# A change to a kernel

A Trainium2 kernel in raw Bass. Each change is traced through the code before it is run; then its result is given, and at the end why.

## The inputs

From the reference program:

~~~python
D_MODEL = 1024
BATCH = 1
SEQ = 256
DEPTH = 2
N_MIXERS = 2
N_GLA_LAYERS = (DEPTH + 1) // 2
N_SB_LAYERS = DEPTH // 2
D_FF = 2816
EPS = 1e-6
GLA_HEADS = 4
GLA_DK = D_MODEL // 2
GLA_DV = D_MODEL
GLA_HK = GLA_DK // GLA_HEADS
GLA_HV = GLA_DV // GLA_HEADS
GLA_GATE_RANK = 16
GLA_GATE_TAU = 16.0
GLA_CHUNK = 64
GLA_IN_COLS = GLA_DK + GLA_DK + GLA_DV + GLA_DV + GLA_GATE_RANK
SB_HEADS = 16
SB_HD = D_MODEL // SB_HEADS
SB_QBLOCK = 128
SB_IN_COLS = 3 * D_MODEL
DEPTH_2 = 1
N_META = 16
NORM_EPS = 1e-6
SSM_WIDTH = D_MODEL // 2
SSM_GROUP = 16
SSM_GROUPS = SSM_WIDTH // SSM_GROUP
SSM_STATE = 64
ML_WIDTH = D_MODEL
ML_HEADS = 4
ML_HEAD_DIM = ML_WIDTH // ML_HEADS
ML_CHUNK = 64
ML_CONV = 4
ML_QKV_BLOCK = 4
PEER_HEADS = 8
PEER_NKEYS = 128
PEER_EXPERTS = PEER_NKEYS * PEER_NKEYS
PEER_TOPK = 16
PEER_QDIM = 256
PEER_HALF = PEER_QDIM // 2
PEER_TOKEN_BLOCK = 256
IN_COLS = SSM_WIDTH + 2 * ML_WIDTH + 2 * D_MODEL
_drawn_inputs = setup_inputs
def setup_inputs(seed=0):
    out = dict(first_inputs(seed))
    for name, value in second_inputs(seed + 1).items():
        if name != "x":
            out[name + "_2"] = value
    return out
def setup_inputs(seed=0):
    import zlib
    import numpy as np
    out = dict(_drawn_inputs(seed))
    spreads = {}
    factors = {'ffn2_norm': 3.636,
     'gla_o_norm': 3.187,
     'ssm_a_re_2': 64.0,
     'ssm_a_im_2': 40.656,
     'ssm_log_dt_2': 42.64,
     'ssm_b_re_2': 51.456,
     'ssm_b_im_2': 51.44,
     'ssm_c_re_2': 53.32,
     'ssm_c_im_2': 53.64,
     'ssm_w_glu_2': 10.582,
     'ssm_b_glu_2': 178.587,
     'ml_conv_b_2': 3.092,
     'ml_norm_g_2': 4.697,
     'norm2_g_2': 5.113,
     'final_norm_g_2': 21.953,
     'ml_skip_2': 3.249}
    for name, (base, spread) in spreads.items():
        noise = np.random.default_rng([zlib.crc32(name.encode()), seed]).standard_normal(out[name].shape)
        drawn = base * np.exp(spread * noise) if base else spread * noise
        out[name] = __import__('jax').numpy.asarray(drawn.astype(out[name].dtype))
    for name, factor in factors.items():
        out[name] = (out[name] * factor).astype(out[name].dtype)
    return out
~~~

## The kernel

This version passes the check below. Parts that the changes do not touch are left out, as marked.

~~~python
from contextlib import ExitStack
import numpy as np
import concourse.bass as bass
from concourse import mybir
F32 = mybir.dt.float32
BF16 = mybir.dt.bfloat16
F32R = mybir.dt.float32r
U32 = mybir.dt.uint32
ACT = mybir.ActivationFunctionType
ALU = mybir.AluOpType
AX_X = mybir.AxisListType.X
P = 128
D = 1024
DC = D // P
SEQ = 256
META = 16
# ... lines 17 to 19 left out
GLA_H, GLA_K, GLA_V, GLA_RANK, GLA_C = 4, 128, 256, 16, 64
# ... lines 21 to 37 left out
PE_H, PE_K, PE_N = 8, 16, 128
HK = PE_H * PE_K
PE_SLOTS = 8
# ... lines 41 to 81 left out
class Counted:
    def __init__(self, sem):
        self.sem, self.n = sem, 0
    def __call__(self, ins):
        self.n += 1
        return ins.then_inc(self.sem, 1)
    def settle(self, eng):
        eng.wait_ge(self.sem, self.n)
# ... lines 90 to 92 left out
    def take(self, *dims):
        n = int(np.prod(dims))
        a = self.t[:, self.at:self.at + n]
        self.at += n
        assert self.at <= self.width, self.at
        if len(dims) == 2:
            a = a.rearrange("p (a b) -> p a b", b=dims[1])
        elif len(dims) == 3:
            a = a.rearrange("p (a b c) -> p a b c", b=dims[1], c=dims[2])
        elif len(dims) == 4:
            a = a.rearrange("p (a b c d) -> p a b c d", b=dims[1], c=dims[2], d=dims[3])
        return a
# ... lines 105 to 137 left out
    hi, lo = (p.rearrange("p (c m) -> p c m", c=kc) for p in parts_of(k, n))
# ... lines 139 to 148 left out
def mm_both(k, pe, n, bank, arrives=None, leaves=None):
    hi, lo = (p.rearrange("p (c m) -> p c m", c=DC) for p in parts_of(k, n))
    halves = k.ps[:, bank, :].rearrange("p (a t) -> p a t", a=2)
# ... lines 152 to 160 left out
def refill(k, act, n, i=None):
# ... lines 162 to 170 left out
    act.activation(parts_of(k, m)[0], raw_slot(k, m), ACT.Copy).then_inc(k.hi_done, 1)
# ... lines 172 to 175 left out
def keep_warm(k, pe, count, bank=4, lo=0):
    for _ in range(count):
# ... lines 178 to 186 left out
def norm_act(k, act, r, e, x, gain, between=lambda: None, late_first=True, behind=lambda: None):
    if k.x_mode == "fed":
        for c in range(DC):
            act.wait_ge(*k.x_made[c])
            act.activation(k.xs[:, 0, c, 0:SEQ], k.x_chunk(c), ACT.Copy, scale=gain_col(k, gain, c)).then_inc(k.xh_ready, 1)
# ... lines 192 to 196 left out
    for i in range(4):
# ... lines 198 to 200 left out
        act.activation(k.sq[:, 2 * i:2 * i + 2, 0:SEQ] if i else sum_bank(k, 7), src, ACT.Square).then_inc(k.sq_ready, 1)
# ... lines 202 to 209 left out
    act.activation(k.rms[:, 0:SEQ], k.ps[:, 7, 0:SEQ], ACT.Sqrt, bias=k.eps, scale=1.0 / D).then_inc(k.rms_ready, 1)
# ... lines 211 to 214 left out
def copy_x(k, act, x):
    for h in range(2):
        act.activation(x[:, 4 * h:4 * h + 4, :], k.x_half(h), ACT.Copy).then_inc(k.x_copied, 1)
# ... lines 218 to 222 left out
        hi, lo = (p.rearrange("p (c m) -> p c m", c=DC) for p in parts_of(k, n0 + i))
# ... lines 224 to 229 left out
        hi = parts_of(k, n0 + i)[0].rearrange("p (c m) -> p c m", c=DC)
# ... lines 231 to 237 left out
def sum_squares(k, dve, r, bank=7, sq=None, t0=0, first=1, last=4):
# ... lines 239 to 291 left out
def columns_act(k, act, q):
    act.wait_ge(k.col_ss, q + 1)
    act.activation(k.rcol, k.ps[:, 5:7, 0], ACT.Sqrt, bias=k.eps, scale=1.0 / D).then_inc(k.col_rms, 1)
def columns_dve(k, dve, q, ready=None):
# ... lines 296 to 299 left out
    else:
        dve.reciprocal(k.rcol, k.rcol).then_inc(ready, 1)
# ... lines 302 to 305 left out
        k.dve_tiles += engs.count("D")
# ... lines 307 to 315 left out
def setup(k, block):
    @block.vector
    def _(dve):
        k.dve(dve.memset(k.eps, EPS))
        k.dve(dve.memset(k.eps_eps, EPS * EPS))
        k.dve(dve.memset(k.quarter, TWO_PI / 4))
        k.dve(dve.memset(k.ones, 1.0))
        k.dve(dve.memset(k.one_col, 1.0))
        k.dve(dve.memset(k.neg_ones, -1.0))
        k.dve(dve.memset(k.zero_bf, 0.0))
        k.dve(dve.memset(k.ones_row, 1.0))
    @block.gpsimd
    def _(pool):
        k.pool(pool.memset(k.ident, 1.0))
        k.pool(pool.memset(k.keep_ge, 1.0))
        k.pool(pool.memset(k.keep_gt, 1.0))
        k.pool(pool.memset(k.neg_tri, -1.0))
        k.pool(pool.memset(k.head_row, 1.0))
        k.pool(pool.memset(k.block4, 1.0))
        k.pool(pool.iota(k.iota16, pattern=[[0, 16], [1, 16]], base=0, channel_multiplier=0,
                         allow_small_or_imprecise_dtypes=True))
        k.pool.settle(pool)
        k.pool(pool.affine_select(out=k.ident, in_=k.ident, compare_op=ALU.is_equal, fill=0.0, base=0,
                                  pattern=[[1, P]], channel_multiplier=-1))
        k.pool(pool.affine_select(out=k.keep_ge, in_=k.keep_ge, compare_op=ALU.is_ge, fill=0.0, base=0,
                                  pattern=[[1, P]], channel_multiplier=-1))
        k.pool(pool.affine_select(out=k.keep_gt, in_=k.keep_gt, compare_op=ALU.is_gt, fill=0.0, base=0,
                                  pattern=[[1, P]], channel_multiplier=-1))
        k.pool(pool.affine_select(out=k.neg_tri, in_=k.neg_tri, compare_op=ALU.is_ge, fill=0.0, base=0,
                                  pattern=[[-1, P]], channel_multiplier=1))
        k.pool(pool.affine_select(out=k.head_row, in_=k.head_row, compare_op=ALU.is_equal, fill=0.0, base=0,
                                  pattern=[[1, ML_H], [0, P]], channel_multiplier=-1))
        k.pool(pool.affine_select(out=k.block4, in_=k.block4, compare_op=ALU.is_ge, fill=0.0, base=0,
                                  pattern=[[-4, 32]], channel_multiplier=1))
        k.pool.settle(pool)
        k.pool(pool.affine_select(out=k.block4, in_=k.block4, compare_op=ALU.is_ge, fill=0.0, base=3,
                                  pattern=[[4, 32]], channel_multiplier=-1))
    @block.gpsimd
    def _(pool):
        pool.engine_nop().then_inc(k.consts_made, 1)
    for engine in (block.scalar, block.vector, block.tensor):
# ... lines 357 to 364 left out
def weights_in(k, block, wstream):
    @block.sync
    def _(sp):
        (x_dst, x_src), (gain_dst, gain_src) = k.first_loads
        sp.dma_start(gain_dst, gain_src).then_inc(k.x_in, 16)
        sp.dma_start(k.raw[:, 0, :], wstream[0]).then_inc(k.landed[0], 16)
        sp.dma_start(x_dst, x_src).then_inc(k.x_in, 16)
        for n in range(1, RAW):
            sp.dma_start(k.raw[:, n, :], wstream[n]).then_inc(k.landed[n], 16)
        for dst, src in k.small_loads:
            sp.dma_start(dst, src).then_inc(k.small_in, 16)
        w0, p0 = AT["w_out"], AT["peer_q"]
        full = w0 // RAW
        assert w0 % RAW == 0
        with sp.Fori(1, full) as i:
            for s in range(RAW):
                sp.wait_ge(k.lo_done, (i - 1) * RAW + (s + 1))
                sp.dma_start(k.raw[:, s, :], wstream[bass.ds(i * RAW + s, 1)].rearrange("a p m -> p (a m)")
                             ).then_inc(k.landed[s], 16)
        sp.wait_ge(k.mix_ready, 3 * DC)
        for j in range(DC):
            sp.dma_start(k.w_last[:, j, :], wstream[w0 + j]).then_inc(k.last_in[j // 2], 16)
        sp.dma_start(query_slot(k, 14), wstream[p0 + 14]).then_inc(k.query_in[4], 16)
        for n in range(RAW):
            sp.wait_ge(k.lo_done, w0 + n - RAW + 1)
            sp.dma_start(query_slot(k, n), wstream[p0 + n]).then_inc(k.landed[n % RAW], 16)
        for j in range(2 * SPLIT):
            if j % 2 == 0:
                sp.wait_ge(k.tile_done, w0 - SPLIT + j // 2 + 1)
            sp.dma_start(query_slot(k, RAW + j), wstream[p0 + RAW + j]).then_inc(k.query_in[j // 2], 16)
        sp.dma_start(query_slot(k, 15), wstream[p0 + 15]).then_inc(k.query_in[5], 16)
def low_parts(k, block, first, last):
    @block.gpsimd
    def _(pool):
        def one(n, i=None):
            pool.wait_ge(k.hi_done, n + 1 if i is None else i * BODY + (n + 1))
            hi, lo = parts_of(k, n)
            pool.tensor_tensor(lo, raw_slot(k, n), hi.bitcast(F32), ALU.subtract).then_inc(k.lo_done, 1)
        turns = (last - first) // BODY
        if turns > 1:
            with pool.Fori(0, turns) as i:
                for j in range(BODY):
                    one(first + j, i)
        for n in range(first + BODY * turns if turns > 1 else first, last):
            one(n)
def s5_functions(k, act, part):
# ... lines 411 to 413 left out
    else:
# ... lines 415 to 418 left out
        act.activation(k.s5_half, k.s5_theta, ACT.Sin, scale=0.5).then_inc(k.s5_act, 1)
# ... lines 420 to 491 left out
def s5_angles(k, act, first, last):
    act.wait_ge(k.s5_turns, 1)
    for c in range(first, min(last, S5_C)):
        act.activation(k.s5_es[:, c, :], k.s5_iota, ACT.Copy, scale=k.s5_tmp[0][:, c:c + 1]).then_inc(k.s5_angle, 1)
def s5_table(k, act, p):
# ... lines 497 to 501 left out
    act.activation(es, es, ACT.Sin, scale=-S5_TURN)
    act.activation(ec, ec, ACT.Sin, bias=k.quarter, scale=-S5_TURN).then_inc(k.s5_made, 1)
def feed_forward(k, block, q, gain, packet, at_end=lambda dve: None):
# ... lines 505 to 510 left out
    both = lambda bank: k.ps[:, bank, :].rearrange("p (a t) -> p a t", a=2)
    halves = lambda bank: k.ps[:, bank, :].rearrange("p (a t) -> p t a", a=2)
# ... lines 513 to 517 left out
    def _(act):
        def first_part(n):
            act.wait_ge(k.landed[n], 16)
            act.activation(parts_of(k, n)[0], raw_slot(k, n), ACT.Copy).then_inc(k.hi_done, 1)
        def first_high(c):
            act.activation(k.xs[:, 0, c, 0:SEQ], x[:, c, :], ACT.Copy, scale=gain_col(k, gain, c)).then_inc(k.xh_ready, 1)
# ... lines 524 to 555 left out
    def _(dve):
# ... lines 557 to 577 left out
        def one(b, f, n_gate, n_up, second=False):
# ... lines 579 to 584 left out
            dve.tensor_reduce(k.gate_t[:, b, :], halves(4 + b), AX_X, ALU.add).then_inc(k.gate_ready, 1)
# ... lines 586 to 588 left out
            dve.tensor_reduce(h, halves(6 + b), AX_X, ALU.add).then_inc(k.up_summed, 1)
# ... lines 590 to 613 left out
    def _(pe):
# ... lines 615 to 628 left out
        def down(b, n, wait, f, begin=False, stop=False):
# ... lines 630 to 660 left out
def add_projection(k, block, packet, ready, count, bank, gain, beside=(), by_chunk=False, beside_dve=lambda dve: None, whole=False, first=1):
    tiles = Tiles(k, ["D"] * 8)
# ... lines 663 to 668 left out
    def _(pe):
        for n in range(8):
            if n == 0:
                pe.wait_ge(ready, count - DC + first if by_chunk else count)
            wait_packet(k, pe, packet + n)
            arrives = (ready, count - DC) if n == 0 and by_chunk else None
            mm_both(k, pe, packet + n, bank[n], arrives, k.xs_free if n == 7 else None).then_inc(k.tile_done, 1)
    @block.scalar
    def _(act):
        def copy(n):
            act.wait_ge(k.dve_emptied, base + n + 1)
            if n >= 6:
                act.wait_ge(k.xl_ready, DC * e + n + 1)
            act.activation(k.x[:, n, META:TOK], tile(n), ACT.Copy).then_inc(k.x_copied, 1)
        def high(c):
            if c < DC - 1:
                act.wait_ge(k.xs_free, frees + c + 1)
            act.wait_ge(k.dve_emptied, base + c + 1)
            if whole:
                act.activation(k.over_xs[:, 0, c, 0:SEQ], tile(c), ACT.Copy, scale=gain_col(k, gain, c)
                               ).then_inc(k.xl_ready, 1)
                return
            act.activation(k.xs[:, 0, c, 0:SEQ], tile(c), ACT.Copy, scale=gain_col(k, gain, c)).then_inc(k.xh_ready, 1)
        for n in range(6):
            refill(k, act, packet + n)
            copy(n)
            for step in beside[n:n + 1]:
                step(act)
        for c in range(6):
            high(c)
        refill(k, act, packet + 6)
        high(6)
        high(7)
        copy(6)
        copy(7)
    @block.vector
    def _(dve):
        def add(n):
            dve.wait_ge(k.tile_done, packet + n + 1)
            k.dve(dve.tensor_tensor(k.x[:, n, META:TOK], k.ps[:, bank[n], SEQ:2 * SEQ], k.x[:, n, META:TOK], ALU.add))
            k.dve.settle(dve)
            dve.tensor_tensor(tile(n), tile(n), k.x[:, n, META:TOK], ALU.add).then_inc(k.dve_emptied, 1)
        def rest(c):
            dve.wait_ge(k.xh_ready, DC * e + c + 1)
            dve.scalar_tensor_tensor(out=k.xs[:, 1, c, 0:SEQ], in0=tile(c), scalar=gain_col(k, gain, c),
                                     in1=k.xs[:, 0, c, 0:SEQ].bitcast(F32), op0=ALU.mult, op1=ALU.subtract
                                     ).then_inc(k.xl_ready, 1)
        for n in range(7):
            add(n)
            if n == 1:
                beside_dve(dve)
        if whole:
            add(7)
            return
        for c in range(late):
            rest(c)
        add(7)
        for c in range(late, DC):
            rest(c)
    k.x_mode, k.late = "projected", packet + 7
def wide_packets(k, pe, n0, banks, free, lo=0, hi=4):
# ... lines 730 to 733 left out
        hi, lo = (p.rearrange("p (c m) -> p c m", c=2) for p in parts_of(k, n0 + j))
# ... lines 735 to 740 left out
def gated_linear_attention(k, block, gain):
    x = k.x[:, :, META:TOK]
    sm, ps = k.small, k.ps
# ... lines 744 to 748 left out
    take = k.arena.take
    H, B, C = GLA_H, GLA_B, GLA_C
# ... lines 751 to 765 left out
    rms = take(H, SEQ)
    wlr = sm["w_lr"].rearrange("p (c m) -> p c m", c=DC)
    tiles = Tiles(k, ["D"] * 20)
    p0 = AT["gla_in"]
    bank = [4, 5, 2, 3] + [n % 4 for n in range(4, 8)]
    k.copies += 2
    copies = k.copies
    for engine in (block.scalar, block.vector, block.tensor):
        engine(lambda e: e.wait_ge(k.small_in, 16 * len(k.small_loads)))
    @block.scalar
    def _(act):
# ... lines 777 to 781 left out
        k.act(act.activation(az, az, ACT.Exp, scale=-1.0))
        k.act.settle(act)
        act.activation(az, az, ACT.Ln, bias=k.one_col).then_inc(k.gla_act, 1)
# ... lines 785 to 787 left out
        for h in range(H):
            for i in range(B):
                act.activation(eq[:, h, C * i:C * (i + 1)], cum[:, h, C * i:C * (i + 1)], ACT.Exp,
                               bias=down_[:, h, i:i + 1], scale=1.0 / 16)
                last = act.activation(ek[:, h, off[i]:off[i + 1]], cum[:, h, 0:C * (i + 1)], ACT.Exp,
                                      bias=up[:, h, i:i + 1], scale=-1.0 / 16)
# ... lines 794 to 796 left out
        def square(h):
            act.wait_ge(k.gla_o, h + 1)
            act.activation(osq[:, h, :], ps[:, 6 + h % 2, :], ACT.Square).then_inc(k.gla_sq, 1)
        def root(i):
            q = rms[:, 2 * i:2 * i + 2, :]
            act.wait_ge(k.gla_ss, i + 1)
            k.act(act.activation(q, ps[:, 4 + i, :].rearrange("p (a t) -> p a t", a=2), ACT.Ln,
                                 bias=k.eps, scale=1.0 / GLA_V))
            k.act.settle(act)
            act.activation(q, q, ACT.Exp, scale=-0.5).then_inc(k.gla_rms, 1)
# ... lines 807 to 826 left out
    def _(dve):
# ... lines 828 to 901 left out
        def normed(h):
# ... lines 903 to 905 left out
            dve.tensor_tensor(oh, oh, bcast(rms[:, h, :], 2), ALU.mult).then_inc(k.gla_normed, 1)
# ... lines 907 to 933 left out
    def _(pe):
# ... lines 935 to 1021 left out
def stick_breaking(k, block, gain, ins):
    x = k.x[:, :, META:TOK]
    ps = k.ps
# ... lines 1025 to 1029 left out
    take = k.arena.take
# ... lines 1031 to 1037 left out
    tiles = Tiles(k, ["D"] * 20)
# ... lines 1039 to 1043 left out
    bank = lambda h: pair_bank[h // 2] + h % 2
# ... lines 1045 to 1047 left out
    def _(act):
        norm_act(k, act, r, e0, x, gain, between=lambda: s5_functions(k, act, 0))
        def softplus(p):
# ... lines 1051 to 1058 left out
            act.activation(a, a, ACT.Ln, bias=k.one_col).then_inc(k.sb_ln, 1)
# ... lines 1060 to 1076 left out
        for p in range(3, PAIRS + 1):
            if p == PAIRS // 2:
                act.wait_ge(k.gains_made, 1)
                act.dma_start(k.w_if, ins["w_if"]).then_inc(k.w_if_in, 16)
# ... lines 1081 to 1084 left out
    def _(dve):
# ... lines 1086 to 1151 left out
    def _(pe):
# ... lines 1153 to 1230 left out
def between_act(k, act, r1, e, final):
# ... lines 1232 to 1234 left out
    act.activation(k.xs[:, 0, :, 0:META], k.meta_ps, ACT.Copy).then_inc(k.meta_high, 1)
    act.wait_ge(k.gains_made, 1)
    for c in range(DC):
        act.wait_ge(*k.x_made[c])
        act.activation(k.xs[:, 0, c, META:TOK], k.x_chunk(c), ACT.Copy, scale=k.both_gains[:, c:c + 1]).then_inc(k.xh_ready, 1)
# ... lines 1240 to 1252 left out
    act.activation(k.rms[:, META:TOK], k.ps[:, 6, 0:SEQ], ACT.Identity, bias=k.eps_eps, scale=EPS / D).then_inc(k.eps_part, 1)
    act.activation(k.rms_first, k.ps[:, 6, 0:SEQ], ACT.Sqrt, bias=k.eps, scale=1.0 / D).then_inc(k.rms_ready, 1)
    act.wait_ge(k.var_made, 1)
    act.activation(k.rms, k.rstd, ACT.Sqrt).then_inc(k.rms_ready, 1)
# ... lines 1257 to 1284 left out
def input_and_states(k, block, final, gain):
    ps, sm = k.ps, k.small
# ... lines 1287 to 1290 left out
    take = k.arena.take
# ... lines 1292 to 1306 left out
    tiles = k.in_tiles = Tiles(k, ["D"] * 36)
    cw = sm["conv_w"].rearrange("p (c m) -> p c m", c=DC)
    bank = [5, 4, 0, 2] + [(1, 0, 2)[n % 3] for n in range(32)]
# ... lines 1310 to 1314 left out
    def _(act):
        between_act(k, act, r, e0, final)
        for n in range(36):
            refill(k, act, p0 + n)
            if n in S5_SINES_AT:
                s5_table(k, act, S5_SINES_AT[n])
            if n == 3:
                act.wait_ge(k.dve_emptied, tiles.base[0] + 4)
                for to, at in ((0, P // 2), (P // 2, 0)):
                    act.dma_start(k.u_turned[to:to + P // 2], k.u[at:at + P // 2, 1:4, :]).then_inc(k.small_in, 16)
            c = n - CONV_AT
            if 0 <= c < DC:
                act.wait_ge(k.dve_emptied, tiles.base[0] + 4 + c + 1)
                if c >= 4:
                    act.wait_ge(k.ml_conv, c - 3)
                act.activation(k.xc[:, c, :], k.xm[:, c, 0:TOK], ACT.Identity, bias=sm["conv_b"][:, c:c + 1],
                               scale=cw[:, c, 0:1])
                for j in range(1, 4):
                    i = act.activation(k.taps[:, c % 4, j - 1, :], k.xm[:, c, j:j + TOK], ACT.Copy, scale=cw[:, c, j:j + 1])
                i.then_inc(k.ml_tap, 1)
            if n in SIGMOIDS_AT:
                lo = SIGMOIDS_AT[n]
                act.wait_ge(k.dve_emptied, tiles.base[0] + 12 + lo + DC)
                s = k.sig[:, lo:lo + DC, :]
                act.activation(s, s, ACT.Sigmoid).then_inc(k.sig_made, 1)
            c = 2 * (n - SILU_AT)
            if 0 <= c < DC:
                for i in range(c, c + 2):
                    act.wait_ge(k.ml_conv, i + 1)
                    act.activation(k.xc[:, i, :], k.xc[:, i, :], ACT.Silu).then_inc(k.ml_xc, 1)
        act.preload_act_table(ACT.Gelu_apprx_tanh)
        for j in range(4):
            act.wait_ge(k.s5_y, j + 1)
            act.activation(y[:, j, :], y[:, j, :], ACT.Gelu_apprx_tanh).then_inc(k.s5_gelu, 1)
    @block.vector
    def _(dve):
# ... lines 1351 to 1414 left out
    def _(pe):
# ... lines 1416 to 1461 left out
def convolve(k, block, first, last):
    @block.gpsimd
    def _(pool):
# ... lines 1465 to 1502 left out
def mlstm(k, block):
    ps, sm = k.ps, k.small
    spans = ((0, P), (P, P), (2 * P, TOK - 2 * P))
    cols = ((0, SEQ), (SEQ, P + META), (SEQ + P + META, META))
# ... lines 1507 to 1509 left out
    take = k.arena.take
# ... lines 1511 to 1535 left out
    rms = old[:, 6 * SEQ:8 * SEQ].rearrange("p (b t) -> p b t", b=2)
# ... lines 1537 to 1540 left out
    def _(act):
        act.wait_ge(k.s5_h, S5_C)
        def q_copied(c):
            act.wait_ge(k.ml_qkv, 2 * c + 1)
            act.activation(q_all[:, c, :], ps[:, (2 * c) % 4, 0:TOK], ACT.Copy).then_inc(k.act_emptied, 1)
        def vt_copied(s):
            n = spans[s][1]
            for half in range(2):
                act.wait_ge(k.ml_vt, 2 * s + half + 1)
                act.activation(vt[s][0:n, half * 512:(half + 1) * 512], ps[0:n, 4 + half, :], ACT.Copy).then_inc(k.ml_vtc, 1)
        act.wait_ge(k.ml_gate, 1)
        act.activation(g8[0:2 * ML_H, :], ps[0:2 * ML_H, 4, 0:TOK], ACT.Identity, bias=k.b_if[:, :]).then_inc(k.ml_act, 1)
# ... lines 1553 to 1560 left out
        act.activation(az[R, :], az[R, :], ACT.Ln, bias=k.one_col[R, :]).then_inc(k.ml_act, 1)
# ... lines 1562 to 1578 left out
        def decays(h):
# ... lines 1580 to 1583 left out
            for i, (lo, n) in enumerate(spans):
                act.activation(part(dm[:, b], i, n), ps[0:n, b, asks[i] - META:SEQ], ACT.Exp, bias=ccol[0:n, i, h:h + 1],
                               scale=-1.0)
            act.activation(em[:, b, :], ps[:, b, SEQ:2 * SEQ], ACT.Exp, scale=-1.0).then_inc(k.ml_exp, 1)
        def inverse(h):
# ... lines 1589 to 1592 left out
            act.activation(d, d, ACT.Exp, scale=-1.0).then_inc(k.ml_inv, 1)
        def root(h):
# ... lines 1595 to 1598 left out
            act.activation(q, q, ACT.Exp, scale=-0.5).then_inc(k.ml_rms, 1)
        def square(h):
# ... lines 1601 to 1603 left out
            act.activation(hsq[:, h % 2, :], ps[:, head_bank[h], :], ACT.Square).then_inc(k.ml_sq, 1)
        def high(h):
            act.wait_ge(k.ml_normed, h + 1)
            act.activation(k.xs[:, 0, 2 * h:2 * h + 2, 0:SEQ], ps[:, head_bank[h], :].rearrange("p (e t) -> p e t", e=2),
                           ACT.Copy).then_inc(k.ml_high, 1)
# ... lines 1609 to 1633 left out
    def _(dve):
# ... lines 1635 to 1670 left out
        for s, (lo, n) in enumerate(spans):
# ... lines 1672 to 1756 left out
    def _(pe):
# ... lines 1758 to 1814 left out
        for s, (lo, n) in enumerate(spans):
# ... lines 1816 to 1833 left out
        def weigh(o, lhs, b):
            for i, (lo, n) in enumerate(spans):
# ... lines 1836 to 1886 left out
def mix_out(k, block, ins):
    packet = AT["ml_out"]
    ps = k.ps
    sums = k.mixes
    k.mixes += DC + 1
    bank = (4, 2, 3, 5, 0, 1, 6, 7)
    @block.tensor
    def _(pe):
        def some(n, chunks):
            hi, lo = (p.rearrange("p (c m) -> p c m", c=DC) for p in parts_of(k, packet + n))
            for c in chunks:
                if c == 0:
                    wait_packet(k, pe, packet + n)
                if n == 0 and c % 2 == 0:
                    pe.wait_ge(k.mix_ready, sums - DC + c + 2)
                last = matmul3(pe, ps[:, bank[n], 0:SEQ], hi[:, c, :], lo[:, c, :], k.xs[:, 0, c, 0:SEQ], k.xs[:, 1, c, 0:SEQ],
                               c == 0, c == DC - 1, skip_group_check=True)
            if chunks[-1] == DC - 1:
                last.then_inc(k.tile_done, 1)
        some(0, (0, 1))
        k.last_squares()
        some(0, (2, 3))
        some(1, (0, 1, 2, 3))
        some(2, (0, 1, 2, 3))
        for n in range(3):
            some(n, (4, 5))
        for n in range(3):
            some(n, (6, 7))
        for n in range(3, 8):
            wait_packet(k, pe, packet + n)
            mm_packet(k, pe, packet + n, ps[:, bank[n], 0:SEQ]).then_inc(k.tile_done, 1)
    @block.scalar
    def _(act):
        act.dma_start(k.peer_gain, bcast_rows(ins["rows"], 0)).then_inc(k.rows_in, 16)
        act.dma_start(k.peer_keys, ins["keys"]).then_inc(k.keys_in, 16)
        for n in range(DC):
            refill(k, act, packet + n)
    @block.vector
    def _(dve):
        def total(n, lo=0, hi=SEQ):
            b, s = ps[:, bank[n], lo:hi], k.sig[:, 8 + n, lo:hi]
            k.dve(dve.tensor_tensor(b, b, k.sig[:, 16 + n, lo:hi], ALU.mult))
            k.dve.settle(dve)
            dve.tensor_tensor(s, b, s, ALU.add).then_inc(k.mix_ready, 1)
        dve.wait_ge(k.sig_made, 3)
        for n in range(DC):
            dve.wait_ge(k.tile_done, packet + n + 1)
            if n < DC - 1:
                total(n)
            else:
                total(n, 0, P)
                total(n, P, SEQ)
def peer(k, block, gain, ins, out):
    ps = k.ps
# ... lines 1941 to 1945 left out
    T = (slice(0, P), slice(P, SEQ))
    area = lambda n, t: ps[:, 2 + n // 4, P * (n % 4):P * (n % 4 + 1)] if t else ps[:, 2 + n % 2, 0:P]
    take = k.arena.take
    NS = PE_SLOTS
    GROUPS = 2 * PE_H
    SLOTS = GROUPS * PE_K
# ... lines 1952 to 1955 left out
    ring = [take(2 * D) for _ in range(NS - 2)]
    k.sq = take(DC, TOK)
    ring = ring[4:] + ring[:4]
# ... lines 1959 to 1961 left out
    ring.insert(2, k.small_all[:, old:old + 2 * D])
    ring.insert(3, k.sq.rearrange("p c t -> p (c t)")[:, 0:2 * D])
# ... lines 1964 to 1969 left out
    val, idx, idf = take(2, PE_K), take(2, PE_K).bitcast(U32), take(2, PE_K)
    cv, ci = take(PE_K), take(PE_K).bitcast(U32)
    ab, abf, sel = take(2, PE_K).bitcast(U32), take(2, PE_K), take(2, PE_K)
    one = k.head_all
    gate, total = take(2, PE_K), take(2)
    ids = take(2, PE_K).bitcast(U32)
# ... lines 1976 to 1981 stand in the diff
    def acc(t):
        return ps[:, banks[t][0]:banks[t][1], :]
    def half_at(n, t):
        return ps[:, n % 2, (n // 2 * 2 + t) * P:(n // 2 * 2 + t + 1) * P]
    @block.scalar
    def _(act):
        def square(t, i):
            if t:
                act.wait_ge(k.col_ss, cq + 1)
            act.activation(sq[:, 2 * i:2 * i + 2, :], x[:, 2 * i:2 * i + 2, T[t]], ACT.Square).then_inc(k.sq_ready, 1)
        def scaled(t, c):
            act.wait_ge(k.dve_emptied, emptied + DC * t + c + 1)
            act.activation(k.over_xs[:, 0, c, T[t]], x[:, c, T[t]], ACT.Copy, scale=gain_col(k, gain, c)
                           ).then_inc(k.xl_ready, 1)
        def half(n, t):
# ... lines 1997 to 1999 left out
            act.activation(qT[:, n, T[t]], half_at(n, t), ACT.Copy).then_inc(k.act_emptied if t else k.pr_q, 1)
        def half_scores(h, t):
            act.wait_ge(*((k.pr_s, h + 7) if t else (k.pr_s0, h + 1)))
            act.activation(sc[:, t, h, :], ps[:, 4 + h, t * 256:(t + 1) * 256], ACT.Copy).then_inc(k.pr_sc, 1)
        def tile(n):
            act.wait_ge(*((k.pr_s, n // 2 - 3) if n >= 8 else (k.pr_s0, n // 2 - 1)))
            act.wait_ge(k.tile_done, p0 + order(n) + 1)
            act.activation(qT[:, n % 4, :], ps[:, n % 4, 0:SEQ], ACT.Copy).then_inc(k.act_emptied, 1)
        def scores(h):
            act.wait_ge(k.pr_s, h - 1)
            for t in range(2):
                act.activation(sc[:, t, h, :], ps[:, 4 + h % 2, t * 256:(t + 1) * 256], ACT.Copy).then_inc(k.pr_sc, 1)
        def columns(t):
            act.wait_ge(k.col_ss, cq + t + 1)
            act.activation(k.rcol[:, t:t + 1], ps[:, 5 - t, 0:1], ACT.Sqrt, bias=k.eps, scale=1.0 / D).then_inc(k.col_rms, 1)
        def exponentials(g):
            act.wait_ge(k.pr_g, g + 1)
            act.activation(gate[:, g % 2, :], gate[:, g % 2, :], ACT.Exp, scale=k.rcol[:, g // PE_H:g // PE_H + 1],
                           accum_out=total[:, g % 2:g % 2 + 1]
                           ).then_inc(k.pr_e, 1)
        def slot(n):
            g, b, s = n // PE_K, (n // PE_K) % 2, n % PE_K
# ... lines 2022 to 2024 left out
                act.wait_ge(k.pr_gate, g + 1)
            k.act.settle(act)
            k.act(act.activation(w[:, b, s:s + 1], acts[:, b, s:s + 1], ACT.Copy, scale=gate[:, b, s:s + 1]))
            if n >= 4:
                act.wait_ge(k.px_free, n - 3)
            k.act.settle(act)
# ... lines 2031 to 2036 stand in the diff
                k.act(act.activation(sqs[:, i * 512:(i + 1) * 512], acc(t)[:, i, :], ACT.Square, accum_out=ssq[:, 2 * t + i:2 * t + i + 1]))
            k.act.settle(act)
            k.act(act.activation(rms[:, t:t + 1], ssq[:, 2 * t:2 * t + 1], ACT.Identity, bias=ssq[:, 2 * t + 1:2 * t + 2]))
# ... lines 2040 to 2049 stand in the diff
                square(0, c // 2 - 1)
        half(0, 0)
        half(1, 0)
        half_scores(0, 0)
        square(0, 3)
        act.preload_act_table(ACT.Sqrt)
        columns(0)
# ... lines 2057 to 2062 left out
        for n in range(SLOTS):
# ... lines 2064 to 2067 left out
            g, s = n // PE_K, n % PE_K
# ... lines 2069 to 2078 left out
            if n == 7 * PE_K:
                act.wait_ge(k.tile_done, PACKETS)
                act.dma_start(last_row, bcast_rows(ins["rows"], 1)).then_inc(k.rows_in, 16)
            slot(n)
            if n < 2:
                for c in range(DC // 2 * n, DC // 2 * (n + 1)):
                    scaled(1, c)
            if g == PE_H and s == 3:
                finish(0)
# ... lines 2088 to 2096 stand in the diff
            pe.wait_ge(k.act_emptied, tiles.base[1] + order(n) + 1)
        def tile(n):
            if n >= 8:
                emptied_tile(n - 4)
            query_landed(k, pe, n)
            w = query_slot(k, n).rearrange("p (c m) -> p c m", c=DC)
            for c in range(DC):
# ... lines 2104 to 2108 left out
        def last_part(n, t, lo=0, hi=DC):
# ... lines 2110 to 2165 left out
            last.then_inc(k.pr_t, 1)
        def begin(t):
            for b in range(*banks[t]):
                pe.matmul(ps[:, b, :], k.zero_bf[:, 0:P], k.zero_bf, start=True, stop=False, skip_group_check=True)
            for c in range(DC):
                pe.matmul(ps[:, banks[t][0] + c // 4, (c % 4) * P:(c % 4 + 1) * P], x[:, c, t * P:(t + 1) * P], k.ident,
# ... lines 2172 to 2177 stand in the diff
                last = pe.matmul(ps[:, banks[t][0] + i, :], diag[:, n % 4, :], ring[n % NS][:, D + i * 512:D + (i + 1) * 512],
                                 start=False, stop=ends, skip_group_check=True)
                if ends and i == 0:
                    last.then_inc(k.px_bank, 1)
            last.then_inc(k.px_free, 1)
        last_part(0, 0, 0, DC - 1)
# ... lines 2184 to 2205 left out
        for n in range(SLOTS):
# ... lines 2207 to 2219 left out
            if n == 6 * PE_K + PE_K // 2:
# ... lines 2221 to 2224 left out
    def _(pool):
        for n in range(SLOTS):
            g, b, s = n // PE_K, (n // PE_K) % 2, n % PE_K
            if s == 0:
                pool.wait_ge(k.px_ids, g + 3 if g else 1)
            if n in (1, 8):
                pool.wait_ge(k.px_ids, 2 if n == 1 else 3)
            if NS // 2 <= n < NS:
# ... lines 2233 to 2241 stand in the diff
            dve.wait_ge(*((k.tile_done, w0 + (n | 3) + 1) if t else (k.last_half, n + 1)))
            dve.tensor_tensor(x[:, n, T[t]], area(n, t), x[:, n, T[t]], ALU.add).then_inc(k.dve_emptied, 1)
        def squares(t, first, last):
            for i in range(first, last):
                dve.wait_ge(k.sq_ready, 4 * (r + t) + i + 1)
                step = dve.tensor_tensor(sq[:, 0:2, :], sq[:, 0:2, :], sq[:, 2 * i:2 * i + 2, :], ALU.add)
# ... lines 2248 to 2279 left out
        def experts(b, lo, hi, of=PE_K):
# ... lines 2281 to 2292 left out
            yield lambda: k.dve(dve.tensor_reduce(sel[:, :, lo:hi], o.rearrange("p (i a) b -> p i a b", i=2), AX_X, ALU.add))
            yield lambda: k.dve(dve.scalar_tensor_tensor(out=sel[:, 0, lo:hi], in0=sel[:, 0, lo:hi], scalar=float(PE_N),
                                                         in1=sel[:, 1, lo:hi], op0=ALU.mult, op1=ALU.add))
            yield lambda: dve.tensor_copy(ids[:, b, lo:hi], sel[:, 0, lo:hi]).then_inc(k.px_ids, 1)
        def apart(g):
            if g >= 2:
                dve.wait_ge(k.px_diag, PE_K * (g - 1))
            dve.tensor_scalar(gate[:, g % 2, :], cv, cv[:, 0:1], None, ALU.subtract).then_inc(k.pr_g, 1)
        def gated(g):
            b = g % 2
            def summed():
                dve.wait_ge(k.pr_e, g + 1)
                k.dve(dve.reciprocal(total[:, b:b + 1], total[:, b:b + 1]))
# ... lines 2306 to 2308 left out
        def route(g):
# ... lines 2310 to 2314 left out
            yield from experts(g % 2, 0, PE_K)
            yield from gated(g)
        def first_route():
# ... lines 2318 to 2330 left out
            yield lambda: k.dve(dve.tensor_copy(sel[:, :, 0:1], idx[:, :, 0:1]))
            yield lambda: k.dve(dve.scalar_tensor_tensor(out=sel[:, 0, 0:1], in0=sel[:, 0, 0:1], scalar=float(PE_N),
                                                         in1=sel[:, 1, 0:1], op0=ALU.mult, op1=ALU.add))
            yield lambda: dve.tensor_copy(ids[:, 0, 0:1], sel[:, 0, 0:1]).then_inc(k.px_ids, 1)
# ... lines 2335 to 2349 left out
            yield from experts(0, 8, PE_K)
        def inverse(t):
            dve.wait_ge(k.col_rms, cq + t + 1)
            dve.reciprocal(k.rcol[:, t:t + 1], k.rcol[:, t:t + 1]).then_inc(k.pr_rcol, 1)
            dve.wait_ge(k.pr_rcol, t + 1)
        def run(step):
            if step is not None:
                step()
                k.dve.settle(dve)
        def dot(n):
            t, b, s = n // (SLOTS // 2), (n // PE_K) % 2, n % PE_K
            dve.wait_ge(k.px_in[n % NS], 16 * (n // NS + 1))
# ... lines 2362 to 2367 stand in the diff
            k.dve(dve.reciprocal(rms[:, t:t + 1], rms[:, t:t + 1]))
            k.dve.settle(dve)
            for i in range(2):
# ... lines 2371 to 2376 stand in the diff
        hidden(0, 6)
        gates = list(gated(0))
        for step in gates:
            run(step)
        for g in range(GROUPS):
            steps = list(route(g + 1)) if g + 1 < GROUPS else []
            for s in range(PE_K):
                dot(g * PE_K + s)
                if g == 0 and s < 2:
                    for n in range(DC // 2 * s, DC // 2 * (s + 1)):
                        added(n, 1)
                if g * PE_K + s == PE_NORM_AT:
# ... lines 2389 to 2401 stand in the diff
    (k.lo_done, k.xl_ready, k.tile_done, k.hi_done, k.xh_ready, k.sq_ready, k.ss_ready,
     k.rms_ready, k.turned, k.col_ss, k.col_rms, k.dve_emptied, k.act_emptied, k.x_in,
     k.consts_made, k.small_in, k.gate_ready, k.silu_ready, k.up_made, k.h_made, k.h_high,
     k.h_ready, k.x_added, k.mix_ready, k.gains_made, k.eps_part, k.var_made, k.sig_made,
     k.rows_in, k.keys_in, k.stored) = (
        sem(n) for n in """lo_done xl_ready tile_done hi_done xh_ready sq_ready ss_ready rms_ready turned
        col_ss col_rms dve_emptied act_emptied x_in consts_made small_in gate_ready
        silu_ready up_made h_made h_high h_ready x_added mix_ready gains_made
        eps_part var_made sig_made rows_in keys_in stored""".split())
# ... lines 2411 to 2425 left out
    (k.pr_half, k.pr_q, k.pr_s0, k.pr_s, k.pr_sc, k.pr_rcol, k.pr_t, k.pr_ht, k.pr_g, k.pr_e, k.pr_gate, k.px_bank) = (
        sem(n) for n in """pr_half pr_q pr_s0 pr_s pr_sc pr_rcol pr_t pr_ht pr_g pr_e pr_gate px_bank""".split())
    (k.px_dot, k.px_diag, k.px_free, k.px_ids, k.px_rms, k.px_out) = (
        sem(n) for n in """px_dot px_diag px_free px_ids px_rms px_out""".split())
def build_program(nc, ins, out, upto=99, probe=None):
    with ExitStack() as ctx:
# ... lines 2432 to 2436 left out
        k.ps = ctx.enter_context(nc.psum_tensor("ps", [P, 8, 512], F32))
# ... lines 2438 to 2450 left out
        k.px_in = [ctx.enter_context(nc.semaphore(f"px_in{s}")) for s in range(PE_SLOTS)]
# ... lines 2452 to 2459 left out
        take = k.arena.take
# ... lines 2461 to 2463 left out
        k.rms, k.rstd, k.rcol = take(TOK), take(TOK), take(2)
# ... lines 2465 to 2467 left out
        k.head_all = take(2 * PE_K, PE_K)
# ... lines 2469 to 2471 left out
        k.eps, k.eps_eps, k.one_col, k.both_gains, k.quarter = take(1), take(1), take(1), take(DC), take(1)
        k.ones_row = take(TOK)
        k.s5_r, k.s5_sin, k.s5_cos, k.s5_cre, k.s5_cim = (take(S5_C) for _ in range(5))
        k.s5_dt, k.s5_ere, k.s5_theta, k.s5_half = (take(S5_C) for _ in range(4))
        k.s5_tmp = [take(S5_C) for _ in range(6)]
        g = SMALL["gains"][1]
        k.first_loads = [(k.x[:, :, META:TOK], ins["xT"]), (k.small_all[:, 0:g], ins["small"][:, 0:g])]
        k.small_loads = [
            (k.small_all[:, g:], ins["small"][:, g:]),
            (k.x[:, :, 0:META], ins["metaT"]),
            (k.w_gk2[:, :], ins["w_gk2"]),
            (k.b_if[:, :], ins["b_if"]),
# ... lines 2484 to 2490 left out
        block = ctx.enter_context(nc.Block())
        weights_in(k, block, ins["wstream"])
# ... lines 2493 to 2506 left out
        k.s5_big = [take(S5_C, 64) for _ in range(2)]
        k.w_if = k.arena.t[:, tables:tables + 3 * DC * 8 * ML_H].rearrange("p (m c j o) -> p m c j o", m=3, c=DC, j=4)
        k.s5_iota = k.gate_t.rearrange("p b t -> p (b t)")[:, 0:TOK]
        if upto >= 4:
            feed_forward(k, block, 2, GAIN["ffn1_1"], AT["ffn2"])
            stick_breaking(k, block, GAIN["mix_1"], ins)
# ... lines 2513 to 2540 left out
        if upto >= 8:
            mix_out(k, block, ins)
# ... lines 2543 to 2547 left out
def lay_out(a):
# ... lines 2549 to 2565 left out
    cols = 2 * GLA_H * GLA_K + 2 * D
# ... lines 2567 to 2608 left out
    for n, (_, w) in SMALL.items():
# ... lines 2610 to 2623 left out
def kernel(**inputs):
# ... lines 2625 to 2628 left out
    ins = {n: nc.dram_tensor(n, v.shape, mybir.dt.from_np(v.dtype), kind="ExternalInput").ap()
# ... lines 2630 to 2634 left out
~~~

## The check

Each version is built for the chip and then run in the instruction-level simulator with its race detector on. The run must end, and the outputs must be finite and agree with the reference within bounds. A version can fail by a data race, a semaphore race, a deadlock, NaN or inf, wrong values, a read of memory that it has not written, or a refusal by the build. The simulator fills memory that was never written with NaN and refuses most reads of bytes that still belong to an earlier tile.

## Change 1, to the kernel above

~~~diff
--- before.py
+++ after.py
@@ -1976,6 +1976,7 @@
     dots, acts, w = take(2, PE_K), take(2, PE_K), take(2, PE_K)
     diag = take(4, P)
     ssq, rms = take(4), take(2)
+    last_ids = take(2).bitcast(U32)
     last_row, res, sqs = k.raw[:, 1, :], k.raw[:, 2:4, :], k.raw[:, 4, :]
     banks = ((6, 8), (0, 2))
     flat = lambda a: a.rearrange("p a b -> p (a b)")
@@ -2031,6 +2032,18 @@
             act.activation(diag[:, n % 4, :], k.ident, ACT.Copy, scale=w[:, b, s:s + 1]).then_inc(k.px_diag, 1)
             if s == PE_EXP_AT and g + 1 < GROUPS:
                 exponentials(g + 1)
+        def finish_last():
+            for i in range(2):
+                act.wait_ge(*((k.px_bank, 2) if i == 0 else (k.px_free, SLOTS)))
+                act.activation(sqs[:, i * 512:(i + 1) * 512], acc(1)[:, i, :], ACT.Square, scale=D ** -0.5,
+                               accum_out=ssq[:, 2 + i:3 + i]).then_inc(k.px_rms, 1)
+            act.wait_ge(k.px_rms, 3)
+            act.wait_ge(k.px_out, 4)
+            act.activation(rms[:, 1:2], ssq[:, 3:4], ACT.Sqrt, bias=ssq[:, 2:3]).then_inc(k.px_rms, 1)
+            act.wait_ge(k.px_out, 6)
+            k.act(act.activation(res[:, 1, 512:D], res[:, 1, 512:D], ACT.Copy, scale=rms[:, 1:2]))
+            k.act.settle(act)
+            act.dma_start(out[P:2 * P, 512:D], res[:, 1, 512:D]).then_inc(k.stored, 16)
         def finish(t):
             for i in range(2):
                 act.wait_ge(*((k.px_bank, t + 1) if i == 0 else (k.px_free, (t + 1) * SLOTS // 2)))
@@ -2040,10 +2053,8 @@
             k.act.settle(act)
             act.activation(rms[:, t:t + 1], rms[:, t:t + 1], ACT.Sqrt, bias=k.eps, scale=1.0 / D).then_inc(k.px_rms, 1)
         def store(t):
-            halves = ((0, 512), (512, D)) if t else ((0, D),)
-            for i, (lo, hi) in enumerate(halves):
-                act.wait_ge(k.px_out, 2 * t + (i + 1 if t else 2))
-                act.dma_start(out[t * P:(t + 1) * P, lo:hi], res[:, t, lo:hi]).then_inc(k.stored, 16)
+            act.wait_ge(k.px_out, 2)
+            act.dma_start(out[t * P:(t + 1) * P, :], res[:, t, :]).then_inc(k.stored, 16)
         for c in range(DC):
             scaled(0, c)
             if c in (2, 4, 6):
@@ -2088,9 +2099,12 @@
             if g == PE_H and s == 7:
                 store(0)
         act.preload_act_table(ACT.Sqrt)
-        finish(1)
-        store(1)
+        finish_last()
         act.wait_ge(k.stored, 48)
+    @block.sync
+    def _(sp):
+        sp.wait_ge(k.px_out, 7)
+        sp.dma_start(out[P:2 * P, 0:512], res[:, 1, 0:512]).then_inc(k.stored, 16)
     @block.tensor
     def _(pe):
         def emptied_tile(n):
@@ -2172,6 +2186,8 @@
                           start=False, stop=False, skip_group_check=True)
         def slot(n):
             pe.wait_ge(k.px_diag, n + 1)
+            if n == SLOTS - 1:
+                pe.wait_ge(k.px_in[SLOTS % NS], 16 * (SLOTS // NS + 1))
             t = n // (SLOTS // 2)
             for i in range(2):
                 ends = n % (SLOTS // 2) == SLOTS // 2 - 1
@@ -2233,9 +2249,20 @@
                 pool.wait_ge(k.tile_done, w0 + 2 * (n - NS // 2) + 2)
             if n >= NS:
                 pool.wait_ge(k.px_free, n - NS + 1)
-            pool.indirect_dma_start(ring[n % NS], None, ins["uv_tab"],
-                                    bass.IndirectOffsetOnAxis(ap=ids[:, b, s:s + 1], axis=0)
-                                    ).then_inc(k.px_in[n % NS], 16)
+            if n < SLOTS - 1:
+                pool.indirect_dma_start(ring[n % NS], None, ins["uv_tab"],
+                                        bass.IndirectOffsetOnAxis(ap=ids[:, b, s:s + 1], axis=0)
+                                        ).then_inc(k.px_in[n % NS], 16)
+            else:
+                pool.wait_ge(k.px_ids, GROUPS + 3)
+                halves = ins["uv_tab"].rearrange("n (i d) -> (n i) d", i=2)
+                pool.indirect_dma_start(ring[n % NS][:, 0:D], None, halves,
+                                        bass.IndirectOffsetOnAxis(ap=last_ids[:, 0:1], axis=0)
+                                        ).then_inc(k.px_in[n % NS], 16)
+                pool.wait_ge(k.px_free, SLOTS - NS + 1)
+                pool.indirect_dma_start(ring[n % NS][:, D:2 * D], None, halves,
+                                        bass.IndirectOffsetOnAxis(ap=last_ids[:, 1:2], axis=0)
+                                        ).then_inc(k.px_in[SLOTS % NS], 16)
     @block.vector
     def _(dve):
         def added(n, t):
@@ -2362,6 +2389,11 @@
             u = ring[n % NS][:, 0:D]
             dve.tensor_tensor_reduce(u, u, ht[t], 1.0, 0.0, ALU.mult, ALU.add, dots[:, b, s:s + 1]
                                      ).then_inc(k.px_dot, 1)
+        pair = sel[:, :, 0:1].rearrange("p a b -> p (a b)")
+        last_halves = (
+            lambda: [k.dve(dve.tensor_scalar(sel[:, i, 0:1], sel[:, 0, PE_K - 1:PE_K], 2.0, float(i), ALU.mult, ALU.add))
+                     for i in range(2)],
+            lambda: dve.tensor_copy(last_ids, pair).then_inc(k.px_ids, 1))
         def finish(t):
             dve.wait_ge(k.rows_in, 32)
             dve.wait_ge(k.px_rms, t + 1)
@@ -2371,6 +2403,18 @@
                 cols = slice(i * 512, (i + 1) * 512)
                 dve.scalar_tensor_tensor(out=res[:, t, cols], in0=acc(t)[:, i, :], scalar=rms[:, t:t + 1],
                                          in1=last_row[:, cols], op0=ALU.mult, op1=ALU.mult).then_inc(k.px_out, 1)
+        def finish_last():
+            for i in range(2):
+                cols = slice(i * 512, (i + 1) * 512)
+                dve.wait_ge(*((k.px_bank, 2) if i == 0 else (k.px_free, SLOTS)))
+                dve.tensor_tensor(res[:, 1, cols], acc(1)[:, i, :], last_row[:, cols], ALU.mult).then_inc(k.px_out, 1)
+                if i == 0:
+                    dve.wait_ge(k.px_rms, 2)
+                    dve.tensor_tensor(ssq[:, 2:3], ssq[:, 2:3], k.eps, ALU.add).then_inc(k.px_out, 1)
+            dve.wait_ge(k.px_rms, 4)
+            dve.reciprocal(rms[:, 1:2], rms[:, 1:2]).then_inc(k.px_out, 1)
+            dve.wait_ge(k.px_out, 6)
+            dve.tensor_scalar(res[:, 1, 0:512], res[:, 1, 0:512], rms[:, 1:2], None, ALU.mult).then_inc(k.px_out, 1)
         for step in first_route():
             run(step)
         dve.wait_ge(k.rows_in, 16)
@@ -2389,13 +2433,15 @@
                     squares(1, 1, 4)
                 if g * PE_K + s == PE_NORM_AT + 2:
                     inverse(1)
+                if g == GROUPS - 1 and s < 2:
+                    run(last_halves[s])
                 for step in steps[2 * s:2 * s + 2] if s < PE_K - 1 else steps[2 * s:]:
                     run(step)
                 if g == PE_H - 1 and s == 8:
                     hidden(1, 2)
                 if g == PE_H and s == 5:
                     finish(0)
-        finish(1)
+        finish_last()
 class Shared:
     pass
 def name_semaphores(k, sem):
~~~

### Trace

1. Hunks in order.
 - `last_ids = take(2).bitcast(U32)`: 8 more bytes per partition of arena.
 - ACT `finish_last`: reads `acc(1)` (banks 0 and 1), writes `sqs`, `ssq[:, 2:4]`, `rms[:, 1:2]`, `res[:, 1, 512:D]`; uses `px_bank`, `px_free`, `px_rms`, `px_out`, `stored`.
 - `store` is reduced to t = 0; the tail calls `finish_last()`.
 - A new SP block stores `res[:, 1, 0:512]` after `px_out` 7.
 - PE `slot(255)` gains a wait on `px_in[0]`.
 - Pool slot 255 becomes two half-row gathers, on `px_in[7]` and `px_in[0]`.
 - DVE `last_halves` uses `sel`, `last_ids`, `px_ids`.
 - DVE `finish_last` uses `acc(1)`, `res`, `ssq`, `rms`, `px_out`; the last hunk makes the calls.

2. Allocation. `take` asserts `self.at <= self.width`; the total cannot be formed from the printed lines, and growth is two words. `last_ids` is first written by `dve.tensor_copy(last_ids, pair)`, and the pool reads it only after `pool.wait_ge(k.px_ids, GROUPS + 3)`.

3. `px_ids` count. `first_route` shows one increment for column 0 and one from `experts(0, 8, PE_K)`. The pool's waits of 1, 2 and 3 at slots 0, 1 and 8 fit three increments for group 0. Each `route(g)` adds one, so group 15 brings the count to 18, matching `g + 3`. `last_halves[1]` makes it 19 = `GROUPS + 3`. It runs after dot(241), which needs only gathers issued long before slot 255, so no cycle forms.

4. Index values. Is `sel[:, 0, 15:16]` still the expert of slot 255? At g = 15 `steps` is empty, so no later route overwrites it; `experts` left its combined number there before copying to `ids`. Step 0 writes 2·id to `sel[:, 0, 0:1]` and 2·id + 1 to `sel[:, 1, 0:1]`; neither overlaps column 15. Step 1 follows a `settle` inside `run`. The largest value is 32767, exact in fp32. `pair` merges a size-2 dimension with a size-1 dimension, giving step 16, count 2. The passing `"a p m -> p (a m)"` on a one-row slice also merges a size-1 dimension whose step does not fit, so size-1 dimensions are evidently tolerated.

5. Gather addresses. `uv_tab` rows of 2·D become two rows of D under `"n (i d) -> (n i) d"`. Row 2·id fills `ring[7][:, 0:D]` and row 2·id + 1 fills `ring[7][:, D:2 * D]`, the halves read by `dot` and PE. Values agree.

6. `px_in` counts. Slots 0, 8, ..., 248 give `px_in[0]` 32 increments, 512. The second half adds 16, and PE waits for 16·33 = 528. Could that increment satisfy dot(248)'s wait for 512 early? Pool first executes `pool.wait_ge(k.px_free, SLOTS - NS + 1)`, 249, so slot 248 has left PE, which needed its diag, hence its dot. The wait for 512 was already met. `px_in[7]` gets 32 increments and dot(255) waits for 512. Closed.

7. Ring reuse. Slot 255 overwrites `ring[7]` after `px_free` ≥ 248, when slot 247 is finished. dot(255) touches only 0:D in place; the second gather writes D:2D. PE reads that half after both `px_diag` 256 and `px_in[0]` 528. Closed without deadlock, since slot 248 depends on neither half.

8. `px_rms` and `px_out`. After t = 0 they stand at 1 and 2. DVE's scaled half 0 makes `px_out` 3, the epsilon add 4, half 1 makes 5, the reciprocal 6, the final scale 7. ACT's squares make `px_rms` 2 and 3, the root 4. The epsilon add waits for `px_rms` 2 (column 2 of `ssq` written); ACT's root waits for `px_rms` 3 and `px_out` 4; the reciprocal waits for `px_rms` 4. Could increment 5 stand in for 4? Both come from VectorE, whose queue is strict FIFO in the Trainium skill's PSUM page. ACT's scaling of `res[:, 1, 512:D]` waits for 6, and the seventh increment itself follows a wait for 6, so the write of that half is included.

9. Arithmetic. `Square` with `scale=D ** -0.5` sums x²/D, the two halves and EPS add under the root, and the reciprocal multiplies x·gain. This equals the former result. `last_row` was waited for by `rows_in` 32 in `finish(0)`.

10. Stores. `store(0)`, ACT's half and SP's half each add 16, so `stored` 48 is reachable. SP waits for `px_out` 7, after the in-place scale of 0:512. ACT settles before its own store. Closed.

11. Bank sharing. `banks = ((6, 8), (0, 2))`, so `acc(1)[:, 0, :]` is bank 0 and `acc(1)[:, 1, :]` is bank 1. ACT: `act.wait_ge(*((k.px_bank, 2) if i == 0 else (k.px_free, SLOTS)))`, then a Square reading `acc(1)[:, i, :]`. DVE: the same wait, then `dve.tensor_tensor(res[:, 1, cols], acc(1)[:, i, :], last_row[:, cols], ALU.mult)`. Is any edge between the two reads of bank 0? DVE's wait for `px_rms` 2 stands after its read, and ACT's first wait on `px_out` (4) stands after both squares. Neither engine waits for the other, and one PE increment releases both.

12. Is a read beside a read harmless? The Trainium skill, PSUM page, says two engines on one bank and 32-partition quadrant at once raise `PSUM_COLLISION`, ScalarE read with VectorE read included, and readers mostly get wrong data. Both instructions cover all 128 partitions and all 512 columns, so every quadrant overlaps.

13. Did removed code supply the order? The old `finish(t)` in DVE began with `dve.wait_ge(k.px_rms, t + 1)`, raised only by ACT's final root, after both squares had been settled. That order is gone for t = 1. Elsewhere, `add_projection` has ACT's `copy(6)` wait for `xl_ready` although `copy` and `rest` share only the PSUM read; that wait keeps two readers apart.

14. Bank 1. DVE reaches its read after the `px_rms` 2 wait and then `px_free` 256; ACT waits for 256 as well. ACT's second Square is not ordered against it: `px_rms` 2 covers only the first. The same pair is open again.

15. Weighing. Counts, gathers, values and stores close. The one fault is two engines reading bank 0, then bank 1, with nothing between them; both are released by the same PE increment, so overlap is likely, and the bank 0 pair is met first. The remaining doubt is whether the check reports a conflict between two reads. The forecast is a PSUM bank conflict.

Verdict before the run: it fails with a data race (chance of passing: 33 in 100).

### Result

The version failed with a data race.

~~~text
PsumBankConflict: PSUM bank conflict (core 0): Activation READ(ps) and the earlier DVE READ(ps) both use PSUM bank 0, partitions 0-31, and nothing orders them: the earlier instruction is DVE instruction #2345 and engine Activation is only synchronized with DVE instructions through #2344.
Prior Instruction I-14666 : DVE TensorTensor wait:S[px_bank]>=2 out=[dt.float32@raw_set+3072:[[6144, 128], [1, 512]]] in=[dt.float32@ps_set:[[4096, 128], [1, 512]], dt.float32@raw_set+1024:[[6144, 128], [1, 512]]] op=AluOpType.mult  update:S[px_out]++1
Current Instruction I-10946 : ACT Activation wait:S[px_bank]>=2 out=[dt.float32@raw_set+4096:[[6144, 128], [1, 512]], dt.float32@arena_set+32576:[[32700, 128], [1, 1]]] in=[dt.float32@ps_set:[[4096, 128], [1, 512]], 0, 0.03125, 0] func=ActivationFunctionType.Square  update:S[px_rms]++1
~~~

## Trying a fix

Steps 11 and 14 found this: DVE #2345 is the half-0 TensorTensor, Activation the first Square, both released by `px_bank` 2 on bank 0. Each DVE read must follow the matching Square; `px_rms` 2 and 3 count exactly those two Squares, covering bank 1 as well.

~~~diff
--- before.py
+++ after.py
@@ -2407,5 +2407,5 @@
             for i in range(2):
                 cols = slice(i * 512, (i + 1) * 512)
-                dve.wait_ge(*((k.px_bank, 2) if i == 0 else (k.px_free, SLOTS)))
+                dve.wait_ge(k.px_rms, i + 2)
                 dve.tensor_tensor(res[:, 1, cols], acc(1)[:, i, :], last_row[:, cols], ALU.mult).then_inc(k.px_out, 1)
                 if i == 0:
~~~

Each VectorE read now follows ScalarE's Square of the same bank, and that Square already follows PE, so the matrix order is inherited. The Squares wait on nothing from VectorE, so no cycle forms; `px_out` still runs 3 to 7 and `px_rms` 2 to 4. No space or count changes. Both half gathers were reached before the first report; only the final scaling and stores remain unproved. Chance of passing: 90 in 100.

The patched version passed the check.

The pass confirms that ordering each DVE read after ACT's Square of the same bank removes the conflict (the patched version was not run on a chip). The patch cures the fault and gives up only the overlap of the two reads in each pair, on bank 0 and on bank 1; the inner `dve.wait_ge(k.px_rms, 2)` is now redundant. "must follow the matching Square" is too strong: the reverse order also separates them. "only the final scaling and stores" omitted the epsilon add, the bank 1 reads, the root and the reciprocal.

## Why change 1 failed

The deciding rule is on the Trainium skill's PSUM page, and the check enforces it: two engines must not access one bank and quadrant at once, reads included. Before the change, DVE's wait in `finish(1)` for ACT's root kept its reads behind both Squares.

A chip would be harmed where the reads overlap: the page measured `PSUM_COLLISION` and mostly wrong data for ScalarE and VectorE reads together (this kernel was not run on a chip).

The trace in hindsight. The forecast was right. Step 11 decided it, and step 12 supplied the rule that reads collide too; step 13 correctly found the lost `dve.wait_ge(k.px_rms, t + 1)`. The result settles the doubt in step 15 whether the check reports two reads. The second pair in step 14, on bank 1, was not named in the failing run; the patched version orders it too, because DVE reads bank 1 only after `px_rms` 3. Step 3 counted `px_ids` with lines of `first_route` left out, and step 4 inferred that the `pair` view is accepted; the patched version changes neither part and passed.

To carry over. When a change lets ScalarE and VectorE both start from a PSUM accumulator as soon as it is finished, check that something orders their two reads, in either direction, for each shared bank and quadrant: one producer's increment that releases both does not order them against each other. The same holds where either access is a write.
